# A change to a kernel

A Trainium2 kernel in raw Bass. Each change is traced through the code before it is run; then its result is given, and at the end why.

## The inputs

From the reference program:

~~~python
D_MODEL = 1024
BATCH = 1
SEQ = 256
DEPTH = 2
GRID_W = 64
CTX_LEN = 256
HEAD_DIM = 64
A_HEADS = 8
A_KV_HEADS = 2
A_WINDOW = 128
A_BLOCK = 128
B_HEADS = 8
NA_ROWS = 8
NA_COLS = 16
QA_W = A_HEADS * HEAD_DIM
KVA_W = A_KV_HEADS * HEAD_DIM
QKVB_W = B_HEADS * HEAD_DIM
EVEN_SPLITS = (QA_W, QA_W + KVA_W, QA_W + 2 * KVA_W, QA_W + 2 * KVA_W + QKVB_W, QA_W + 2 * KVA_W + 2 * QKVB_W)
EVEN_IN = QA_W + 2 * KVA_W + 3 * QKVB_W
EVEN_OUT = (A_HEADS + B_HEADS) * HEAD_DIM
C_HEADS = 16
C_Q_RANK = 384
C_KV_RANK = 256
C_NOPE = 64
C_ROPE = 32
C_V = 64
C_IN = C_Q_RANK + C_KV_RANK + C_ROPE
C_OUT = C_HEADS * C_V
Q_BLOCK = 128
D_FF = 4 * D_MODEL
N_EVEN = (DEPTH + 1) // 2
N_ODD = DEPTH // 2
ROPE_THETA = 10000.0
NORM_EPS = 1e-6
NEG_INF = -1e30
DEPTH_2 = 1
EPS = 1e-6
DN_HEADS = 4
DN_DK = 128
DN_DV = 128
DN_KEY = DN_HEADS * DN_DK
DN_VAL = DN_HEADS * DN_DV
DN_CONV = 3
CHUNK = 64
SC_WIDTH = 512
SC_CONV = 3
FN_GROUPS = 4
FN_GROUP_DIM = 128
N_BRANCH = 3
def setup_inputs(seed=0):
    out = dict(first_inputs(seed))
    for name, value in second_inputs(seed + 1).items():
        if name != "x":
            out[name + "_2"] = value
    return out
def setup_inputs(seed=0):
    import zlib
    import numpy as np
    out = dict(_drawn_inputs(seed))
    spreads = {}
    factors = {'norm_mix': 6.616,
     'a_q_norm': 8.0,
     'a_k_norm': 8.0,
     'a_sink': 8.0,
     'b_q_norm': 8.0,
     'b_k_norm': 8.0,
     'b_rpb': 8.0,
     'o_qa_norm': 8.0,
     'o_kva_norm': 6.375,
     'o_qn_nope': 8.0,
     'o_qn_rope': 8.0,
     'o_kn_nope': 8.0,
     'o_kn_rope': 8.0,
     'ctx_2': 52.552,
     'c_ctx_2': 64.0,
     'b_mod_2': 4.518,
     'norm1_g_2': 8.0,
     'dn_a_log_2': 3.57,
     'dn_dt_bias_2': 2.796,
     'dn_onorm_g_2': 200.0,
     'b_gate_2': 22.071,
     'norm2_g_2': 64.0,
     'final_g_2': 28.005,
     'w_fn_out_2': 5.574}
    for name, (base, spread) in spreads.items():
        noise = np.random.default_rng([zlib.crc32(name.encode()), seed]).standard_normal(out[name].shape)
        drawn = base * np.exp(spread * noise) if base else spread * noise
        out[name] = jnp.asarray(drawn.astype(out[name].dtype))
    for name, factor in factors.items():
        out[name] = (out[name] * factor).astype(out[name].dtype)
    return out
~~~

## The kernel

This version passes the check below. Parts that the changes do not touch are left out, as marked.

~~~python
from contextlib import ExitStack
import numpy as np
import concourse.bass as bass
from concourse import mybir
F32 = mybir.dt.float32
F32R = mybir.dt.float32r
ALU = mybir.AluOpType
ACT = mybir.ActivationFunctionType
AX = mybir.AxisListType
P = 128
D = 1024
DC = D // P
LAT = 256
TOK = 512
# ... lines 15 to 17 left out
GRID = 64
HD = 64
# ... lines 20 to 26 left out
SIDES = 2
EPS = 1e-6
MASKED = -1e30
# ... lines 30 to 36 stand in the diff
        out[name] = slice(at, at + n)
        at += n
    return out, at
PARAMS, N_PARAMS = columns(
    [("cond0", 16), ("cond2", 16), ("ada_b0", 96), ("ada_b1", 96), ("ada_b2", 96),
     ("norms0", 32), ("norms1", 32), ("norms2", 32),
     ("gain_even", 13), ("sink", 8),
# ... lines 44 to 50 stand in the diff
                    ("between", P * len(LEVELS)), ("within", P * len(LEVELS)),
# ... lines 52 to 59 left out
    for part, pos in enumerate((t // GRID, t % GRID)):
# ... lines 61 to 68 left out
def const_arrays():
    i, j = np.arange(P)[:, None], np.arange(P)[None, :]
    shared = np.zeros((P, N_SHARED), np.float32)
# ... lines 72 to 78 stand in the diff
    c0[:, C0["cos"]], c0[:, C0["sin"]] = np.tile(cos, (2, 1)), np.tile(sin, (2, 1))
    c0[:, C0["rot"]] = np.kron(np.eye(2), swap).T
    scale = HD ** 0.5
    q, k = np.arange(LAT)[:, None], np.arange(LAT)[None, :]
    window = np.where(np.abs(q - k) <= 128, 0.0, MASKED * scale)
    first = np.clip(q % GRID - 8, 0, GRID - 16)
    near = np.where((k % GRID >= first) & (k % GRID < first + 16), 0.0, MASKED * scale)
    for name, m in (("window", window), ("near", near)):
        c0[:, C0[name]] = m.reshape(2, P, LAT).transpose(1, 0, 2).reshape(P, 2 * LAT)
    c1 = np.zeros((P, N_C1), np.float32)
# ... lines 89 to 113 left out
WEIGHTS = {
# ... lines 115 to 124 left out
def build(nc, dram, out):
    with ExitStack() as ctx:
        def sb(name, *shape):
            return ctx.enter_context(nc.sbuf_tensor(name, [P, *shape], F32))
        sems = {}
        def sem(name):
            if name not in sems:
                sems[name] = ctx.enter_context(nc.semaphore(name))
            return sems[name]
# ... lines 134 to 138 left out
        ring = [sb(f"weights{r}", SLOT) for r in range(RING)]
        params = sb("params", N_PARAMS)
        shared = sb("shared", N_SHARED)
# ... lines 142 to 160 stand in the diff
            return consts[:, c0_at + s.start:c0_at + s.stop]
# ... lines 162 to 182 left out
        near = take(8, 2 * LAT)
# ... lines 184 to 197 left out
        def split_tensor(name, *shape, at=None):
# ... lines 199 to 208 left out
        w_hi = split_tensor("w_hi", PARTS, PART, P, at=parts_at)
        w_lo = split_tensor("w_lo", PARTS, PART, P, at=parts_at + PARTS * PART * P)
# ... lines 211 to 214 left out
        HID = {}
# ... lines 216 to 261 left out
        groups = {}
        opened = [0]
        closed = [0, 0]
        stream = []
        parts = []
        weights_in = [sem(f"weights_in{r}") for r in range(RING)]
        def filled(eng, tag):
            b, _, n = groups[tag]
            eng.wait_ge(psum_filled[b], n + 1)
        def drained(eng, tag):
            b, n, _ = groups[tag]
            eng.wait_ge(psum_drained[b], n + 1)
        def bank(tag):
            return banks[groups[tag][0]]
        def free(tag):
            return psum_drained[groups[tag][0]]
        def columns512(a):
            return a.rearrange("p a b -> p (a b)").rearrange("p (k c) -> p k c", c=512)
# ... lines 280 to 311 left out
        ATT = {
# ... lines 313 to 324 stand in the diff
        def q_items():
            return [dict(tag=("uq", i), rows=slice(0, MLA_QK), w=LAT, mat=k1("mean96")[0:MLA_QK, :], scale=1.0,
# ... lines 327 to 336 left out
        ROPE = {
# ... lines 338 to 349 left out
        def _(pe):
            mm = nc.tensor.matmul
            def open_group(tag, which=None):
                if which is None:
                    g = opened[0]
# ... lines 355 to 361 stand in the diff
                    groups[tag] = (b, n, closed[which % 2])
                if n:
# ... lines 364 to 371 stand in the diff
                stream.append([name, blk, None])
                pe.wait_ge(weights_in[n % RING], 16 * (n // RING + 1))
                rows, cols, _ = WEIGHTS[name]
                kc = rows // P
                return ring[n % RING][:, 0:kc * cols].rearrange("p (k c) -> p k c", c=cols)
            def release_block(tag):
                stream[-1][2] = tag
            def product(tag, kc, lhsT, rhs, rows=slice(0, P), width=TOK, before=None):
                b = open_group(tag)
                for k in range(kc):
                    if before:
                        before(k)
                    last = mm(b[rows, 0:width], lhsT(k), rhs(k), start=k == 0, stop=k == kc - 1)
                close(last, tag)
            def linear(name, act, width, before=None, tag=None, blocks=None, only=None):
                rows, cols, nb = WEIGHTS[name]
# ... lines 388 to 396 left out
            def split_linear(name, blocks, hi, lo, width, tag, before=None):
# ... lines 398 to 400 left out
                for blk in blocks:
                    stream.append([name, blk, None])
                    for mi in range(cols // P):
                        t = tag(m)
                        b = open_group(t)
                        for k0 in range(0, kc, PART):
# ... lines 407 to 409 left out
                            pe.wait_ge(sem("w_hi_ready"), q + 1)
                            pe.wait_ge(sem("w_lo_ready"), q + 1)
                            for k in range(k0, k0 + n):
# ... lines 413 to 417 left out
                                last = mm(b[:, 0:width], wl, hi(k), start=False, stop=k == kc - 1)
                            if k0 + n < kc:
                                used[0] += 1
                                last.then_inc(sem("part_used"), 1)
                                parts[-1][3] = used[0]
                        parts[-1][3] = t
                        close(last, t)
# ... lines 425 to 487 stand in the diff
                for c in range(DC):
                    pe.wait_ge(sem(f"{name}_sq"), c + 1)
                    ins = mm(b[:, 0:width], ones, sq[:, c % 2, 0:width], start=c == 0, stop=c == DC - 1)
                    if c < DC - 1:
                        ins.then_inc(sem(f"{name}_used"), 1)
                close(ins, t)
# ... lines 494 to 500 left out
            def rope(name, i):
                acts, rows, swap, _, _, _, src = ROPE[name]
# ... lines 503 to 506 left out
            def attention(name):
# ... lines 508 to 510 left out
                for i in range(n + lag + 1):
                    if i < n:
                        u = units[i]
                        t = (name, "s", i)
                        b = open_group(t)
                        ins = mm(b[:, 0:u["n"]], u["q"], u["k"], start=True, stop=u["bias"] is None)
# ... lines 517 to 524 stand in the diff
                        t = (name, "t", j)
# ... lines 526 to 531 left out
                    if i > lag:
# ... lines 533 to 538 left out
                        for kt, v in enumerate(u["v"]):
                            ins = mm(b[u["rows"], u["cols"]], v, a["probT"][j % 3][:, kt * P:(kt + 1) * P],
# ... lines 541 to 547 stand in the diff
                hi, lo = HID[f"mlp{n}"]
# ... lines 549 to 554 left out
                def down(q):
                    split_linear(f"mlp_down{n}", [2 * q, 2 * q + 1], lambda k: hi[:, (8 * q + k) % keep, :],
                                 lambda k: lo[:, (8 * q + k) % keep, :], width, lambda m: (f"mlp_down{n}", 8 * q + m),
# ... lines 558 to 569 stand in the diff
                for mi in range(4):
                    i = blk * 4 + mi
# ... lines 572 to 592 left out
            pe.wait_ge(sem("near_ready"), 1)
# ... lines 594 to 596 left out
            attention("even")
# ... lines 598 to 607 stand in the diff
                product(("cq", i), DC, lambda k: w[:, k, i * P:(i + 1) * P], lambda k: h[:, k, 0:LAT], width=LAT,
                        before=h_ready("mix1") if i == 0 else None)
            product(("ckv", 0), DC, lambda k: w[:, k, 384:512], lambda k: h[:, k, :])
            release_block(("ckv", 0))
            w = take_block("odd_in_b", 0)
            product(("ckv", 1), DC, lambda k: w[:, k, 0:P], lambda k: h[:, k, :])
            for name, n, width in (("cq", 3, LAT), ("ckv", 2, TOK)):
                t = (name, "ss")
                b = open_group(t)
                for i in range(n):
                    pe.wait_ge(sem(f"{name}_sq"), i + 1)
                    ins = mm(b[:, 0:width], ones, sq[:, i % 2, 0:width], start=i == 0, stop=i == n - 1)
                    if i < n - 1:
# ... lines 621 to 661 left out
            attention("odd")
# ... lines 663 to 672 stand in the diff
                product(("ba", t), DC, lambda k: h[:, k, t * P:(t + 1) * P], lambda k: w[:, k, :], width=16,
# ... lines 674 to 758 left out
            for s in range(4):
# ... lines 760 to 774 left out
                for d in range(2):
# ... lines 776 to 780 left out
                        heads(("S", d, s), lambda hd: KD[d][:, hs(hd)], lambda hd: VN[d][:, hs(hd)])
# ... lines 782 to 788 stand in the diff
                for hd in range(DN_HEADS):
                    ins = nc.tensor.transpose(b[:, hs(hd)], otok[:, t, hs(hd)], ident)
# ... lines 791 to 797 left out
            linear("fn_out", lambda k: fnT[:, k, :], LAT, lambda k: drained(pe, ("f2", k)))
# ... lines 799 to 806 stand in the diff
                         lambda m: ("ffn_out", m), lambda k, m: pe.wait_ge(sem("ffn_hid"), k + 1) if m == 0 else None)
            norm("final", LAT)
        def part_free(eng, q):
            if q >= PARTS:
                end = parts[q - PARTS][3]
                if isinstance(end, tuple):
# ... lines 813 to 821 stand in the diff
        def split_part(w, q):
            return w[:, q % PARTS, 0:parts[q][2] // P, :]
# ... lines 824 to 839 left out
        def _(sp):
            def load(dst, src, s):
                sp.dma_start(dst, src).then_inc(sem(s), 16)
            load(params[:, :], dram["params"], "consts_in")
            for n, (name, blk, tag) in enumerate(stream):
                if n >= RING:
# ... lines 846 to 851 stand in the diff
                size = rows // P * cols
                load(ring[n % RING][:, 0:size], dram[name][blk], f"weights_in{n % RING}")
        @block.scalar
        def _(act):
            A = nc.scalar.activation
# ... lines 857 to 873 stand in the diff
                    if c >= 2:
                        act.wait_ge(sem(f"{name}_used"), c - 1)
                    A(sq[:, c % 2, 0:width], x[:, c, 0:width], ACT.Square).then_inc(sem(f"{name}_sq"), 1)
                t = (name, "ss")
# ... lines 878 to 884 stand in the diff
                    for s in range(width // LAT):
                        act.wait_ge(sem(f"{name}_m"), c * (width // LAT) + s + 1)
# ... lines 887 to 901 stand in the diff
# ... lines 902 to 905 left out
            def item_root(name, i):
# ... lines 907 to 911 left out
                A(root[it["rows"], i % 2, 0:it["w"]], bank(t)[it["rows"], 0:it["w"]], ACT.Sqrt,
                  bias=eps[it["rows"], :]).then_inc(free(t), 1)
# ... lines 914 to 916 left out
            split = [0]
            def split_until(end):
                while split[0] < end:
                    q = split[0]
                    split[0] += 1
                    n = parts[q][0]
                    act.wait_ge(weights_in[n % RING], 16 * (n // RING + 1))
                    part_free(act, q)
                    A(split_part(w_hi, q), raw_part(q), ACT.Copy).then_inc(sem("w_hi_ready"), 1)
# ... lines 926 to 932 left out
            def mlp(name, width, func, end):
# ... lines 934 to 941 left out
                for step, i in mlp_groups(name):
# ... lines 943 to 950 left out
                    ins.then_inc(free(tag) if name == "ffn" else sem(f"{name}_relu"), 1)
# ... lines 952 to 958 left out
            def attention(name):
                a = ATT[name]
# ... lines 961 to 970 stand in the diff
# ... lines 971 to 973 left out
                        A(a["prob"][i % 4][:, 0:u["n"]], bank(t)[:, 0:u["n"]], ACT.Exp, bias=stat[:, 1, i:i + 1],
                          scale=a["scale"], accum_out=stat[:, 2, i:i + 1]).then_inc(free(t), 1)
# ... lines 976 to 983 stand in the diff
                        filled(act, t)
                        if j >= 3:
# ... lines 986 to 998 stand in the diff
# ... lines 999 to 1004 left out
# ... lines 1005 to 1011 stand in the diff
            filled(act, ("cq", 2))
            act.dma_start(x[:, :, LAT:TOK], dram["ctx2"]).then_inc(sem("ctx2_in"), 16)
            for name, n, width, rank in (("cq", 3, LAT, Q_RANK), ("ckv", 2, TOK, KV_RANK)):
                for i in range(n):
# ... lines 1016 to 1020 left out
                    A(sq[:, i % 2, 0:width], bank((name, i))[:, 0:width], ACT.Square).then_inc(sem(f"{name}_sq"), 1)
# ... lines 1022 to 1048 left out
            attention("odd")
# ... lines 1050 to 1056 stand in the diff
                drained(e, ("mlp_down1", 24 + c))
# ... lines 1058 to 1060 left out
            A(beta, gsum[:, :, 0:8], ACT.Sigmoid).then_inc(sem("gate_parts"), 1)
            A(dtmp[:, 1], dtmp[:, 1], ACT.Exp, scale=-1.0).then_inc(sem("act_chain"), 1)
            A(decay[:, 0:8], par("a_log"), ACT.Exp).then_inc(sem("gate_parts"), 1)
            act.wait_ge(sem("act_chain"), 1)
            A(dtmp[:, 2], dtmp[:, 1], ACT.Ln, bias=1.0).then_inc(sem("gate_parts"), 1)
# ... lines 1066 to 1130 left out
            for s in range(4):
                for d in range(2):
                    if s:
                        filled(act, ("o2" if SCAN[d][s - 1] < 2 else "S", d, s - 1))
                    else:
# ... lines 1136 to 1143 stand in the diff
            for i in range(24):
                split_until(min(parts_before("gate"), PART_END[("gate", i)] + PARTS))
                filled(act, ("gate", i))
                A(gates[:, i, :], bank(("gate", i))[:, 0:LAT], ACT.Sigmoid, bias=par("b_gate")[:, i:i + 1])\
                    .then_inc(free(("gate", i)), 1)
            for i in range(5):
                if i < 4:
# ... lines 1151 to 1153 left out
                    A(sq[:, i % 2, 0:LAT], onT[:, i, :], ACT.Square).then_inc(sem("on_sq"), 1)
# ... lines 1155 to 1164 left out
            norm("final", LAT, lambda e, c: drained(e, ("ffn_out", c)), None)
# ... lines 1166 to 1170 left out
        def _(dve):
            V = nc.vector
            count = [0]
            def link(ins):
# ... lines 1175 to 1193 stand in the diff
                                            in1=g[:, 8 * at:8 * at + 8, :], op0=ALU.add, op1=ALU.mult))
            def norm(name, width, n, at):
                drained(dve, (name, "ss"))
                link(V.reciprocal(root[:, 0, 0:width], root[:, 0, 0:width]))
                for c in range(DC):
                    for s in range(width // LAT):
                        cols = slice(s * LAT, (s + 1) * LAT)
                        V.scalar_tensor_tensor(out=h[:, c, cols], in0=x[:, c, cols],
                                               scalar=gains[n][:, at + c, s:s + 1], in1=root[:, 0, cols],
                                               op0=ALU.mult, op1=ALU.mult).then_inc(sem(f"{name}_m"), 1)
# ... lines 1204 to 1225 left out
            def rope(name, i):
                acts, rows, _, cos, sin, tmp, src = ROPE[name]
# ... lines 1228 to 1231 left out
                V.tensor_tensor(tmp[rows, i % 2, :], bank(t)[rows, 0:LAT], sin[rows, :], ALU.mult)\
                    .then_inc(free(t), 1)
            def attention(name):
                a = ATT[name]
                units, n = a["units"], len(a["units"])
# ... lines 1237 to 1245 stand in the diff
                        filled(dve, t)
# ... lines 1247 to 1249 left out
                        else:
# ... lines 1251 to 1258 stand in the diff
                        drained(dve, (name, "s", j))
                        if u["sink"] is not None:
                            sinks[0] += 1
                            dve.wait_ge(sem("sink_exp"), sinks[0])
                            link(V.tensor_tensor(stat[:, 2, j:j + 1], stat[:, 2, j:j + 1], stat[:, 3, j:j + 1], ALU.add))
# ... lines 1264 to 1271 stand in the diff
                        V.tensor_copy(h[:, c, 0:a["width"]], bank((name, "o", c))[:, 0:a["width"]])\
                            .then_inc(free((name, "o", c)), 1)
            split = [0]
            def split_until(end):
                while split[0] < end:
                    q = split[0]
                    split[0] += 1
                    dve.wait_ge(sem("w_hi_ready"), q + 1)
                    part_free(dve, q)
                    V.tensor_tensor(split_part(w_lo, q), raw_part(q), split_part(w_hi, q).bitcast(F32), ALU.subtract)\
                        .then_inc(sem("w_lo_ready"), 1)
# ... lines 1283 to 1306 left out
            def mlp(name, width, end, n):
# ... lines 1308 to 1314 left out
                for step, i in mlp_groups(name):
# ... lines 1316 to 1331 left out
                    else:
# ... lines 1333 to 1335 left out
                        for s in range(width // LAT):
                            cols = slice(s * LAT, (s + 1) * LAT)
                            ins = V.scalar_tensor_tensor(out=x[:, i % 8, cols], in0=bank(t)[:, cols],
                                                         scalar=mod[n][:, 40 + i % 8, s:s + 1], in1=x[:, i % 8, cols],
# ... lines 1340 to 1375 stand in the diff
            for at, (name, n, width, dst) in enumerate((("cq", 3, LAT, cq), ("ckv", 2, TOK, ckv))):
                drained(dve, (name, "ss"))
                link(V.reciprocal(root[:, at, 0:width], root[:, at, 0:width]))
                for i in range(n):
# ... lines 1380 to 1383 left out
                    V.engine_nop().then_inc(free(t), 1)
                    V.engine_nop().then_inc(sem(f"{name}_scaled"), 1)
# ... lines 1386 to 1392 left out
            for i in range(8):
# ... lines 1394 to 1396 left out
                    rope("uq", 13 + i)
# ... lines 1398 to 1409 stand in the diff
            norm("mix2", TOK, 2, 0)
            for t in range(4):
                filled(dve, ("ba", t))
                V.tensor_copy(gsum[:, t, :], bank(("ba", t))[:, 0:16]).then_inc(free(("ba", t)), 1)
# ... lines 1414 to 1561 left out
            for s in range(4):
# ... lines 1563 to 1604 left out
                for d in range(2):
                    t = SCAN[d][s]
                    if s < 3:
# ... lines 1608 to 1616 left out
                        V.engine_nop().then_inc(free(("S", d, s)), 1)
                    if t < 2:
# ... lines 1619 to 1628 stand in the diff
            for c in range(DC):
# ... lines 1630 to 1640 left out
            for at, name in ((8, "sc_out"), (16, "fn_out"), (0, "dn_out")):
                for c in range(DC):
# ... lines 1643 to 1645 left out
                    V.tensor_tensor(gates[:, at + c, :], gates[:, at + c, :], bank(t)[:, 0:LAT], ALU.mult)\
                        .then_inc(free(t), 1)
# ... lines 1648 to 1654 left out
            residual("o2", 2, 16, LAT)
# ... lines 1656 to 1662 stand in the diff
            for c in range(DC):
                V.scalar_tensor_tensor(out=h[:, c, 0:LAT], in0=x[:, c, 0:LAT], scalar=par("final_g")[:, c:c + 1],
                                       in1=root[:, 0, 0:LAT], op0=ALU.mult, op1=ALU.mult).then_inc(sem("result"), 1)
        @block.gpsimd
        def _(pool):
            def rope(name, i):
                acts, rows, _, cos, _, tmp, src = ROPE[name]
# ... lines 1670 to 1738 left out
        return np.repeat(column(v), 2, axis=1)
# ... lines 1740 to 1746 left out
        return np.stack([column(u), column(v)], axis=2).reshape(P, -1)
# ... lines 1748 to 1787 left out
    par = np.zeros((P, N_PARAMS), np.float32)
# ... lines 1789 to 1795 left out
    near = a["b_rpb"][0][:, dr, dc].reshape(8, 2, P, LAT).transpose(2, 0, 1, 3).reshape(P, 8, 2 * LAT)
# ... lines 1797 to 1799 left out
    feeds, dram = {}, {}
# ... lines 1801 to 1803 left out
        dram[name] = nc.dram_tensor(f"in_{name}", v.shape, F32, kind="ExternalInput").ap()
    out = nc.dram_tensor("out_x", (P, DC, LAT), F32, kind="ExternalOutput").ap()
    build(nc, dram, out)
    got = run_bass_kernel_spmd(nc, [feeds], core_ids=[0]).results[0]["out_x"]
    return np.ascontiguousarray(got.transpose(2, 1, 0).reshape(1, LAT, D))
~~~

## The check

Each version is built for the chip and then run in the instruction-level simulator with its race detector on. The run must end, and the outputs must be finite and agree with the reference within bounds. A version can fail by a data race, a semaphore race, a deadlock, NaN or inf, wrong values, a read of memory that it has not written, or a refusal by the build. The simulator fills memory that was never written with NaN and refuses most reads of bytes that still belong to an earlier tile.

## Change 1, to the kernel above

~~~diff
--- before.py
+++ after.py
@@ -30,7 +30,10 @@
 LEVELS = [1, 2, 4, 8, 16, 32, 64]
 PART = 8
 PARTS = 3
-MAIN_BANKS = 6
+MAIN_BANKS = 5
+ADA_BANK = 5
+SIDE_BANKS = 6
+ADA_WIDE = 32
 def columns(sizes):
     at, out = 0, {}
     for name, n in sizes:
@@ -44,7 +47,7 @@
      ("gain_cq", 3), ("gain_ckv", 2), ("gain_q96", 1), ("gain_kn", 1), ("gain_kr", 1),
      ("conv_qkv", 36), ("conv_sc", 12), ("a_log", 8), ("dt_bias", 8), ("onorm", 1),
      ("b_gate", 24), ("final_g", 8)])
-SHARED, N_SHARED = columns([("ident", P), ("ones", P), ("eps", 1), ("stack", 2)])
+SHARED, N_SHARED = columns([("ident", P), ("ones", P), ("eps", 1), ("fold", ADA_WIDE)])
 C0, N_C0 = columns([("pair", P), ("rot", P), ("cos", LAT), ("sin", LAT), ("window", 2 * LAT), ("near", 2 * LAT)])
 C1, N_C1 = columns([("pair", P), ("mean96", MLA_QK), ("rot96", MLA_QK), ("cos96", LAT), ("sin96", LAT)])
 C2, N_C2 = columns([("until0", P), ("until1", P), ("off0", P), ("off1", P), ("offT0", P), ("offT1", P),
@@ -72,7 +75,7 @@
     shared[:, SHARED["ident"]] = i == j
     shared[:, SHARED["ones"]] = 1.0
     shared[:, SHARED["eps"]] = EPS
-    shared[0:4, SHARED["stack"]] = np.tile(np.eye(2), (2, 1))
+    shared[:, SHARED["fold"]] = np.tile(np.eye(ADA_WIDE), (P // ADA_WIDE, 1))
     c0 = np.zeros((P, N_C0), np.float32)
     c0[:, C0["pair"]] = (i // HD == j // HD) / HD
     cos, sin, swap = rope_tables(HD)
@@ -142,19 +145,19 @@
         consts = sb("consts", N_C2)
         mod = [sb(f"mod{n}", 48, SIDES) for n in range(3)]
         gains = [sb(f"gains{n}", 16, SIDES) for n in range(3)]
-        cond = sb("cond", 2, DC, SIDES)
-        cond_split = ctx.enter_context(nc.sbuf_tensor("cond_split", [P, 2, DC, 2 * SIDES], F32R))
+        cond = sb("cond", 2, DC, 2 * ADA_WIDE - SIDES)
         sq = sb("sq", 2, TOK)
         root = sb("root", 2, TOK)
         stat = sb("stat", 4, 64)
-        ada_row = sb("ada_row", 1, 512)
+        ada_row = root[:, 1, :]
         banks = [ctx.enter_context(nc.psum_tensor(f"bank{b}", [P, 512], F32)) for b in range(8)]
         def par(name):
             return params[:, PARAMS[name]]
         ident = shared[:, SHARED["ident"]]
         ones = shared[:, SHARED["ones"]]
         eps = shared[:, SHARED["eps"]]
-        stack = shared[0:4, SHARED["stack"]]
+        fold = shared[:, SHARED["fold"]]
+        cond_at = slice(ADA_WIDE - SIDES, ADA_WIDE)
         c0_at, c1_at = 0, N_C0
         def k0(name):
             s = C0[name]
@@ -313,12 +316,12 @@
             "even": dict(units=even_units(), scale=HD ** -0.5, prob=prob, probT=probT, width=TOK, lag=3),
             "odd": dict(units=odd_units(), scale=MLA_QK ** -0.5, prob=prob1, probT=probT1, width=LAT, lag=3),
         }
-        ADA_ORDER = [(n, blk) for n in range(3) for blk in range(12)]
-        ADA_PARTS = 4
-        ADA_START, ADA_SPLIT = 4, 29
-        ADA_NORM = 2
-        ada_steps = [i for i in range(1, 68) if i % 5][:2 * (ADA_SPLIT - ADA_START)]
-        ada_ends = [ada_steps[2 * b + 1] for b in range(ADA_SPLIT - ADA_START)]
+        ADA_BATCHES = [(0, 0, 4), (0, 4, 12), (1, 0, 12), (2, 0, 5), (2, 5, 12)]
+        ADA_ORDER = [(batch, n, blk) for batch, (n, lo, hi) in enumerate(ADA_BATCHES) for blk in range(lo, hi)]
+        ADA_ENDS = [sum(hi - lo for _, lo, hi in ADA_BATCHES[:batch + 1]) for batch in range(len(ADA_BATCHES))]
+        ADA_START, ADA_ATT = 4, 25
+        ada_steps = [1 + 8 * j // 3 for j in range(ADA_ATT)]
+        ada_ended = {ada_steps[ADA_ENDS[batch] - ADA_START - 1]: batch for batch in (1, 2, 3)}
         def even_items():
             return [dict(tag=("even", i), rows=slice(0, P), w=TOK, mat=k0("pair"), scale=1.0,
                          outs=[(slice(0, P), par("gain_even")[:, i:i + 1], qk[:, i, :])]) for i in range(13)]
@@ -355,7 +358,7 @@
                     opened[0] += 1
                     b, n = g % MAIN_BANKS, g // MAIN_BANKS
                 else:
-                    b = MAIN_BANKS + which % 2
+                    b = SIDE_BANKS + which % 2
                     n = sum(1 for t in groups.values() if t[0] == b)
                 groups[tag] = (b, n, n)
                 if which is not None:
@@ -364,8 +367,8 @@
                     pe.wait_ge(psum_drained[b], n)
                 return banks[b]
             def close(ins, tag):
-                if groups[tag][0] >= MAIN_BANKS:
-                    closed[groups[tag][0] - MAIN_BANKS] += 1
+                if groups[tag][0] >= SIDE_BANKS:
+                    closed[groups[tag][0] - SIDE_BANKS] += 1
                 ins.then_inc(psum_filled[groups[tag][0]], 1)
             def take_block(name, blk):
                 n = len(stream)
@@ -425,63 +428,31 @@
                         m += 1
                     stream[-1][2] = len(parts)
             used = [0]
-            ada = [0, 0]
-            def ada_turn():
-                split = ada[1] < ADA_SPLIT
-                n, blk = ADA_ORDER[ada[1]]
-                ada[1] += 1
-                drained(pe, ("ada", n, blk))
-                b = open_group(("adaT", n, blk))
+            ada = [0]
+            def ada_block():
+                batch, n, blk = ADA_ORDER[ada[0]]
+                _, lo, hi = ADA_BATCHES[batch]
+                row = SIDES * (blk - lo)
+                w = take_block(f"ada{n}", blk)
+                if ada[0] == 0:
+                    pe.wait_ge(sem("cond_ready"), 2)
+                if blk == lo and batch:
+                    pe.wait_ge(sem("ada_copied"), batch)
+                window = slice(ADA_WIDE - SIDES - row, 2 * ADA_WIDE - SIDES - row)
+                for k in range(DC):
+                    strip = slice(k % 4 * ADA_WIDE, (k % 4 + 1) * ADA_WIDE)
+                    ins = mm(banks[ADA_BANK][strip, :], cond[:, n // 2, k, window], w[:, k, :],
+                             start=blk == lo and k < 4, stop=blk == hi - 1 and k >= 4)
+                ins.then_inc(sem("ada_used"), 1)
+                ada[0] += 1
+                stream[-1][2] = ("ada_used", ada[0])
+            def ada_fold(batch):
+                pe.wait_ge(sem("ada_copied"), batch + 1)
+                b = open_group(("adaT", batch))
                 for mi in range(4):
-                    if split:
-                        ins = mm(b[:, 2 * mi:2 * mi + 2], ada_row[0:4, 0, mi * P:(mi + 1) * P], stack,
-                                 start=True, stop=True)
-                        continue
-                    ins = nc.tensor.transpose(b[:, 2 * mi:2 * mi + 2], ada_row[0:2, 0, mi * P:(mi + 1) * P],
-                                              ident[0:2, 0:2])
-                close(ins, ("adaT", n, blk))
-            def ada_part():
-                n, blk = ADA_ORDER[ada[0]]
-                t = ("ada", n, blk)
-                part = len(parts) % ADA_PARTS
-                if part == 0:
-                    stream.append([f"ada{n}", blk, None])
-                    open_group(t)
-                if part == ADA_PARTS - 1 and ada[1] < ada[0]:
-                    ada_turn()
-                q = len(parts)
-                parts.append([len(stream) - 1, part * PART * P, PART * P, None])
-                pe.wait_ge(sem("w_hi_ready"), q + 1)
-                pe.wait_ge(sem("w_lo_ready"), q + 1)
-                pe.wait_ge(sem("cond_hi"), 2)
-                pe.wait_ge(sem("cond_lo"), 2)
-                last_part = part == ADA_PARTS - 1
-                for k in range(2):
-                    c = cond_split[:, n // 2, 2 * part + k, :]
-                    for w in (w_hi, w_lo):
-                        last = mm(bank(t)[0:4, :], c, columns512(w[:, q % PARTS])[:, k, :],
-                                  start=part == 0 and k == 0 and w is w_hi, stop=last_part and k == 1 and w is w_lo)
-                if last_part:
-                    close(last, t)
-                    parts[-1][3] = t
-                    stream[-1][2] = len(parts)
-                    ada[0] += 1
-                else:
-                    used[0] += 1
-                    last.then_inc(sem("part_used"), 1)
-                    parts[-1][3] = used[0]
-            def ada_step():
-                n, blk = ADA_ORDER[ada[0]]
-                w = take_block(f"ada{n}", blk)
-                pe.wait_ge(sem("cond_ready"), 1 if n < 2 else 2)
-                if ada[1] < ada[0]:
-                    ada_turn()
-                ada[0] += 1
-                b = open_group(("ada", n, blk))
-                for k in range(DC):
-                    last = mm(b[0:2, :], cond[:, n // 2, k, :], w[:, k, :], start=k == 0, stop=k == DC - 1)
-                close(last, ("ada", n, blk))
-                release_block(("ada", n, blk))
+                    ins = mm(b[:, mi * ADA_WIDE:(mi + 1) * ADA_WIDE], ada_row[:, mi * P:(mi + 1) * P], fold,
+                             start=True, stop=True)
+                close(ins, ("adaT", batch))
             def norm(name, width):
                 t = (name, "ss")
                 b = open_group(t)
@@ -517,8 +488,6 @@
                         if u["bias"] is not None:
                             ins = mm(b[:, 0:LAT], ident, u["bias"], start=False, stop=True)
                         close(ins, t)
-                    if name == "even" and i in ada_steps:
-                        ada_part()
                     if lag <= i < n + lag:
                         j = i - lag
                         u = units[j]
@@ -541,7 +510,9 @@
                                      start=kt == 0, stop=kt == len(u["v"]) - 1)
                         ins.then_inc(sem(f"{name}_pv"), 1)
                     if name == "even" and i in ada_steps:
-                        ada_part()
+                        ada_block()
+                    if name == "even" and i - 2 in ada_ended:
+                        ada_fold(ada_ended[i - 2])
             def h_ready(name):
                 return lambda k: pe.wait_ge(sem(f"{name}_h"), k + 1)
             def mlp(n, width):
@@ -558,12 +529,12 @@
                                  lambda k, m: pe.wait_ge(sem(f"mlp{n}_hid"), 8 * q + k + 1) if m == 0 else None)
                 for step, q in MLP_ORDER[n]:
                     (up if step == "up" else down)(q)
-            pe.wait_ge(sem("consts_in"), 48)
-            for part in range(ADA_START * ADA_PARTS):
-                if part == ADA_NORM * ADA_PARTS:
-                    norm("mix0", TOK)
-                ada_part()
-            ada_turn()
+            pe.wait_ge(sem("consts_in"), 32)
+            norm("mix0", TOK)
+            for _ in range(ADA_START):
+                ada_block()
+            ada_fold(0)
+            pe.wait_ge(sem("c0_in"), 16)
             items = ITEMS["even"]
             for blk in range(3):
                 w = take_block("even_in", blk)
@@ -598,10 +569,10 @@
             linear("even_out", lambda k: h[:, k, :], TOK,
                    lambda k: drained(pe, ("even", "o", k)))
             norm("mlp0", TOK)
-            ada_step()
+            ada_block()
             mlp(0, TOK)
             norm("mix1", TOK)
-            ada_step()
+            ada_block()
             pe.wait_ge(sem("c1_in"), 16)
             w = take_block("odd_in", 0)
             for i in range(3):
@@ -663,10 +634,10 @@
             linear("odd_out", lambda k: h[:, k, 0:LAT], LAT,
                    lambda k: drained(pe, ("odd", "o", k)))
             norm("mlp1", LAT)
-            ada_step()
+            ada_block()
             mlp(1, LAT)
             norm("mix2", TOK)
-            ada_step()
+            ada_block()
             pe.wait_ge(sem("c2_in"), 16)
             w = take_block("in2_ba", 0)
             for t in range(4):
@@ -782,7 +753,8 @@
                     if t < 2:
                         heads(("o2", d, s), lambda hd: attnT[:, 2 * d + t, hs(hd)], lambda hd: VN[d][:, hs(hd)])
                 if s < 3:
-                    ada_step()
+                    ada_block()
+            ada_fold(4)
             for t in range(2):
                 pe.wait_ge(sem("o_ready"), t + 1)
                 b = open_group(("oT", t))
@@ -799,8 +771,6 @@
             linear("dn_out", lambda k: onT[:, k, :], LAT, lambda k: pe.wait_ge(sem("on_ready"), k + 1))
             linear("o2", lambda k: merged[:, k, :], LAT, lambda k: pe.wait_ge(sem("merged_ready"), k + 1))
             norm("ffn", LAT)
-            while ada[1] < 36:
-                ada_turn()
             split_linear("ffn_in", range(11), lambda k: h_hi[:, k, 0:LAT], lambda k: h_lo[:, k, 0:LAT], LAT,
                          lambda m: ("ffn_in", m), lambda k, m: pe.wait_ge(sem("ffn_h"), k + 1) if m == 0 else None)
             split_linear("ffn_out", range(8), lambda k: HID["ffn"][0][:, k, :], lambda k: HID["ffn"][1][:, k, :], LAT,
@@ -813,9 +783,6 @@
                     filled(eng, end)
                 else:
                     eng.wait_ge(sem("part_used"), end)
-        def ada_parts_by(i, ahead):
-            taken = ADA_START * ADA_PARTS + 2 * sum(1 for s in ada_steps if s <= i)
-            return min(ADA_SPLIT * ADA_PARTS, taken + ahead)
         def raw_part(q):
             n, at, size, _ = parts[q]
             return ring[n % RING][:, at:at + size].rearrange("p (k c) -> p k c", c=P)
@@ -846,6 +813,8 @@
                     last = stream[n - RING][2]
                     if isinstance(last, int):
                         sp.wait_ge(sem("w_lo_ready"), last)
+                    elif last[0] == "ada_used":
+                        sp.wait_ge(sem("ada_used"), last[1])
                     else:
                         filled(sp, last)
                 rows, cols, _ = WEIGHTS[name]
@@ -857,17 +826,14 @@
             def load(dst, src, s):
                 act.dma_start(dst, src).then_inc(sem(s), 16)
             load(shared[:, :], dram["shared"], "consts_in")
-            load(consts[:, 0:N_C0], dram["c0"], "consts_in")
             load(x[:, :, 0:LAT], dram["x"], "x_in")
             load(x[:, :, LAT:TOK], dram["ctx"], "x_in")
-            load(near[:, :, :], dram["near"], "near_in")
-            load(consts[:, N_C0:N_C0 + N_C1], dram["c1"], "c1_in")
-            act.wait_ge(sem("consts_in"), 48)
+            load(consts[:, 0:N_C0], dram["c0"], "c0_in")
+            act.wait_ge(sem("consts_in"), 32)
+            act.wait_ge(sem("cond_zero"), 1)
             for n, name in enumerate(("cond0", "cond2")):
-                A(cond[:, n, :, :], par(name).rearrange("p (k s) -> p k s", s=SIDES), ACT.Silu)\
+                A(cond[:, n, :, cond_at], par(name).rearrange("p (k s) -> p k s", s=SIDES), ACT.Silu)\
                     .then_inc(sem("cond_ready"), 1)
-                act.wait_ge(sem("cond_ready"), n + 1)
-                A(cond_split[:, n, :, 0:SIDES], cond[:, n, :, :], ACT.Copy).then_inc(sem("cond_hi"), 1)
             def norm(name, width, chunk_ready, shift):
                 for c in range(DC):
                     chunk_ready(act, c)
@@ -878,7 +844,6 @@
                 filled(act, t)
                 A(root[:, 0, 0:width], bank(t)[:, 0:width], ACT.Sqrt, bias=eps, scale=1.0 / D).then_inc(free(t), 1)
                 if shift is not None:
-                    ada_step()
                     norm_shift(name, width, *shift)
             def norm_shift(name, width, n, at):
                 for c in range(DC):
@@ -887,15 +852,11 @@
                         cols = slice(s * LAT, (s + 1) * LAT)
                         ins = A(h[:, c, cols], h[:, c, cols], ACT.Identity, bias=mod[n][:, at + c, s:s + 1])
                     ins.then_inc(sem(f"{name}_h"), 1)
-            ada = [0]
-            def ada_step():
-                n, blk = ADA_ORDER[ada[0]]
-                if ada[0]:
-                    filled(act, ("adaT", *ADA_ORDER[ada[0] - 1]))
-                rows = slice(0, 4 if ada[0] < ADA_SPLIT else 2)
-                ada[0] += 1
-                filled(act, ("ada", n, blk))
-                A(ada_row[rows, 0, :], bank(("ada", n, blk))[rows, :], ACT.Copy).then_inc(free(("ada", n, blk)), 1)
+            def ada_copy(batch):
+                act.wait_ge(sem("ada_used"), ADA_ENDS[batch])
+                if batch:
+                    filled(act, ("adaT", batch - 1))
+                A(ada_row, banks[ADA_BANK][:, :], ACT.Copy).then_inc(sem("ada_copied"), 1)
             def item_square(name, i):
                 it = ITEMS[name][i]
                 filled(act, it["tag"])
@@ -961,10 +922,8 @@
                 units, n = a["units"], len(a["units"])
                 lag = a["lag"]
                 for i in range(n + lag + 1):
-                    if name == "even":
-                        if i - 1 in ada_ends:
-                            ada_step()
-                        split_until(ada_parts_by(i, 1))
+                    if name == "even" and i - 1 in ada_ended:
+                        ada_copy(ada_ended[i - 1])
                     if i < n:
                         u = units[i]
                         t = (name, "s", i)
@@ -976,8 +935,6 @@
                         if u["sink"] is not None:
                             A(stat[:, 3, i:i + 1], par("sink")[:, u["sink"]:u["sink"] + 1], ACT.Exp,
                               bias=stat[:, 1, i:i + 1]).then_inc(sem("sink_exp"), 1)
-                    if name == "even":
-                        split_until(ada_parts_by(i, 2))
                     if lag <= i < n + lag:
                         j = i - lag
                         t = (name, "t", j)
@@ -986,13 +943,14 @@
                             act.wait_ge(sem(f"{name}_pv"), j - 2)
                         w = units[j]["n"]
                         A(a["probT"][j % 3][:, 0:w], bank(t)[:, 0:w], ACT.Copy).then_inc(free(t), 1)
-            for blk in range(ADA_START):
-                if blk == ADA_NORM:
-                    norm("mix0", TOK, lambda e, c: e.wait_ge(sem("x_in"), 32), None)
-                split_until(min(ADA_START * ADA_PARTS, (blk + 1) * ADA_PARTS + 2))
-                ada_step()
+            norm("mix0", TOK, lambda e, c: e.wait_ge(sem("x_in"), 32), None)
+            ada_copy(0)
             norm_shift("mix0", TOK, 0, 0)
             for i in range(13):
+                if i == 3:
+                    load(near[:, :, :], dram["near"], "near_in")
+                if i == 6:
+                    load(consts[:, N_C0:N_C0 + N_C1], dram["c1"], "c1_in")
                 item_square("even", i)
                 if i:
                     item_root("even", i - 1)
@@ -1005,7 +963,6 @@
             attention("even")
             norm("mlp0", TOK, lambda e, c: drained(e, ("even_out", c)), None)
             split_until(split[0] + PARTS - 1)
-            ada_step()
             split_norm("mlp0", TOK, 0, 24)
             mlp("mlp0", TOK, ACT.Relu, parts_before("mlp_down0"))
             norm("mix1", TOK, lambda e, c: drained(e, ("mlp_down0", 24 + c)), (1, 0))
@@ -1050,7 +1007,6 @@
             act.dma_start(consts[:, 0:N_C2], dram["c2"]).then_inc(sem("c2_in"), 16)
             norm("mlp1", LAT, lambda e, c: drained(e, ("odd_out", c)), None)
             split_until(split[0] + PARTS - 1)
-            ada_step()
             split_norm("mlp1", LAT, 1, 24)
             mlp("mlp1", LAT, ACT.Relu, parts_before("mlp_down1"))
             def mix2_ready(e, c):
@@ -1136,8 +1092,7 @@
                         act.wait_ge(sem("TT_ready"), 8)
                         filled(act, ("tt", len(LEVELS) - 1, 3))
                     copy_out(("vn", d, s), VN[d])
-                if s < 3:
-                    ada_step()
+            ada_copy(4)
             filled(act, ("oT", 1))
             for c in range(DC):
                 A(gate_hi[:, c, :], h[:, c, 0:LAT], ACT.Copy).then_inc(sem("gate_in_hi"), 1)
@@ -1175,19 +1130,17 @@
                 count[0] += 1
                 ins.then_inc(sem("vector_chain"), 1)
                 dve.wait_ge(sem("vector_chain"), count[0])
-            ada = [0]
-            def ada_turn():
-                n, blk = ADA_ORDER[ada[0]]
-                ada[0] += 1
-                t = ("adaT", n, blk)
+            def ada_bias(batch):
+                n, lo, hi = ADA_BATCHES[batch]
+                t = ("adaT", batch)
                 filled(dve, t)
-                cols = slice(4 * blk, 4 * blk + 4)
-                V.tensor_tensor(mod[n][:, cols, :], bank(t)[:, 0:8].rearrange("p (m s) -> p m s", s=SIDES),
-                                par(f"ada_b{n}").rearrange("p (m s) -> p m s", s=SIDES)[:, cols, :], ALU.add)\
+                got = bank(t)[:, 0:4 * ADA_WIDE].rearrange("p (m b s) -> p b m s", m=4, s=SIDES)[:, 0:hi - lo, :, :]
+                at = slice(4 * lo, 4 * hi)
+                V.tensor_tensor(mod[n][:, at, :].rearrange("p (b m) s -> p b m s", m=4), got,
+                                par(f"ada_b{n}").rearrange("p (b m s) -> p b m s", m=4, s=SIDES)[:, lo:hi, :, :], ALU.add)\
                     .then_inc(free(t), 1)
+                drained(dve, t)
             def ada_gains(n, at):
-                for blk in range(4 + 6 * at):
-                    drained(dve, ("adaT", n, blk))
                 g = par(f"norms{n}").rearrange("p (m s) -> p m s", s=SIDES)
                 link(V.scalar_tensor_tensor(out=gains[n][:, 8 * at:8 * at + 8, :],
                                             in0=mod[n][:, 8 + 24 * at:16 + 24 * at, :], scalar=1.0,
@@ -1237,9 +1190,8 @@
                 sinks = [0]
                 lag = a["lag"]
                 for i in range(n + lag + 2):
-                    if name == "even":
-                        if i - 1 in ada_ends[1:]:
-                            ada_turn()
+                    if name == "even" and i - 3 in ada_ended:
+                        ada_bias(ada_ended[i - 3])
                     if i < n:
                         u = units[i]
                         t = (name, "s", i)
@@ -1251,8 +1203,6 @@
                             ins = V.tensor_scalar(stat[:, 1, i:i + 1], stat[:, 0, i:i + 1], -a["scale"],
                                                   nsink[:, u["sink"]:u["sink"] + 1], ALU.mult, ALU.min)
                         ins.then_inc(sem(f"{name}_nb"), 1)
-                    if name == "even":
-                        split_until(ada_parts_by(i, 1))
                     if 1 <= i < n + 1:
                         j = i - 1
                         u = units[j]
@@ -1264,8 +1214,6 @@
                         link(V.reciprocal(stat[:, 2, j:j + 1], stat[:, 2, j:j + 1]))
                         pr = a["prob"][j % 4][:, 0:u["n"]]
                         V.tensor_scalar(pr, pr, stat[:, 2, j:j + 1], None, ALU.mult).then_inc(sem(f"{name}_p"), 1)
-                    if name == "even":
-                        split_until(ada_parts_by(i, 2))
                     if i >= lag + 2 and units[i - lag - 2]["last"]:
                         c = units[i - lag - 2]["c"]
                         dve.wait_ge(sem(f"{name}_pv"), i - lag - 1)
@@ -1340,36 +1288,31 @@
                                                          op0=ALU.mult, op1=ALU.add)
                         ins.then_inc(free(t), 1)
             nsink = stat[:, 3, 56:64]
-            dve.wait_ge(sem("consts_in"), 48)
-            for n in range(2):
-                dve.wait_ge(sem("cond_hi"), n + 1)
-                V.tensor_tensor(cond_split[:, n, :, SIDES:], cond[:, n, :, :],
-                                cond_split[:, n, :, 0:SIDES].bitcast(F32), ALU.subtract).then_inc(sem("cond_lo"), 1)
-            split_until(ADA_START * ADA_PARTS)
-            for _ in range(ADA_START):
-                ada_turn()
+            V.memset(cond[:, :, :, :], 0.0).then_inc(sem("cond_zero"), 1)
+            dve.wait_ge(sem("consts_in"), 32)
+            ada_bias(0)
             ada_gains(0, 0)
             dve.wait_ge(sem("x_in"), 32)
             norm("mix0", TOK, 0, 0)
-            dve.wait_ge(sem("near_in"), 16)
             link(V.tensor_scalar(nsink, par("sink"), -1.0, None, ALU.mult))
-            for hd in range(8):
-                ins = V.scalar_tensor_tensor(out=near[:, hd, :], in0=near[:, hd, :], scalar=HD ** 0.5,
-                                             in1=k0("near"), op0=ALU.mult, op1=ALU.add)
-            link(ins)
-            V.engine_nop().then_inc(sem("near_ready"), 1)
             for i in range(13):
                 item_scale("even", i)
+                if i == 9:
+                    dve.wait_ge(sem("c0_in"), 16)
+                    dve.wait_ge(sem("near_in"), 16)
+                    for hd in range(8):
+                        ins = V.scalar_tensor_tensor(out=near[:, hd, :], in0=near[:, hd, :], scalar=HD ** 0.5,
+                                                     in1=k0("near"), op0=ALU.mult, op1=ALU.add)
+                    link(ins)
+                    V.engine_nop().then_inc(sem("near_ready"), 1)
             for i in range(5):
                 rope("even", i)
             attention("even")
             residual("even_out", 0, 16, TOK)
-            ada_turn()
             ada_gains(0, 1)
             split_until(split[0] + PARTS - 1)
             split_norm("mlp0", TOK, 0, 24)
             mlp("mlp0", TOK, parts_before("mlp_down0"), 0)
-            ada_turn()
             ada_gains(1, 0)
             dve.wait_ge(sem("c1_in"), 16)
             norm("mix1", TOK, 1, 0)
@@ -1398,12 +1341,10 @@
                 item_scale("uk", i)
             attention("odd")
             residual("odd_out", 1, 16, LAT)
-            ada_turn()
             ada_gains(1, 1)
             split_until(split[0] + PARTS - 1)
             split_norm("mlp1", LAT, 1, 24)
             mlp("mlp1", LAT, parts_before("mlp_down1"), 1)
-            ada_turn()
             ada_gains(2, 0)
             dve.wait_ge(sem("c2_in"), 16)
             dve.wait_ge(sem("ctx2_in"), 16)
@@ -1619,10 +1560,9 @@
                         filled(dve, ("o2", d, s))
                         link(V.tensor_tensor(otok[:, t, :], otok[:, t, :], bank(("o2", d, s))[:, :], ALU.add))
                         V.engine_nop().then_inc(free(("o2", d, s)), 1)
-                if s < 3:
-                    ada_turn()
             V.engine_nop().then_inc(sem("o_ready"), 1)
             V.engine_nop().then_inc(sem("o_ready"), 1)
+            ada_bias(4)
             for t in range(2):
                 filled(dve, ("oT", t))
                 V.tensor_copy(onT[:, :, t * P:(t + 1) * P], by_head(bank(("oT", t))[:, :])).then_inc(free(("oT", t)), 1)
@@ -1656,7 +1596,6 @@
             ada_gains(2, 1)
             split_until(split[0] + PARTS - 1)
             split_norm("ffn", LAT, 2, 24)
-            ada_turn()
             mlp("ffn", LAT, parts_before("ffn_out"), 2)
             drained(dve, ("final", "ss"))
             link(V.reciprocal(root[:, 0, 0:LAT], root[:, 0, 0:LAT]))
~~~

### Trace

1. Hunks in diff order.
 - Constants: `MAIN_BANKS` goes from 6 to 5. `ADA_BANK = 5`, `SIDE_BANKS = 6` and `ADA_WIDE = 32` are new.
 - `SHARED`: `fold` [128, 32] replaces `stack`.
 - Buffers: `cond` widens to 62 columns, `cond_split` goes, and `ada_row` becomes `root[:, 1, :]`.
 - Batch tables `ADA_BATCHES`, `ADA_ENDS`, `ada_steps` and `ada_ended` replace the part tables.
 - `open_group`/`close`: side banks are now based on `SIDE_BANKS`.
 - PE: `ada_block` and `ada_fold` replace `ada_part`, `ada_step` and `ada_turn`, with semaphores `ada_used` and `ada_copied`.
 - PE call sites: prologue, even attention, around the norms, the scan.
 - SP: a release branch on `"ada_used"`.
 - ACT: load order, `c0_in`, `cond_zero`, `ada_copy`; no ada splitting.
 - DVE: memset of `cond`, `ada_bias`, and the near bias moved into the item loop.

2. The sliding window. `window = slice(30 - row, 62 - row)` with `cond_at = slice(30, 32)`. For row 0 the slice is 30:62, and data sits at local columns 0:2. For row 8 it is 22:54, with data at 8:10. For row 22 (twelfth block) it is 8:40, with data at 22:24. All are inside 62. The other columns are zero through `V.memset(cond...)`, then `cond_zero`, then the ACT Silu, then `cond_ready` 2 before PE. Each byte has a writer before its reader.

3. Accumulation in bank 5. Strips 0, 32, 64 and 96 are each written by k and k+4. `start=blk == lo and k < 4` starts each quadrant once per batch. By the Trainium skill's PSUM page, a first matmul clears the bits of its bank in the quadrants it writes, so strip 1's start leaves strip 0 alone. Later blocks add zeros to other rows. The fold sums p%32 strips, and its four starts in one bank damage no open sum. The numbers hold.

4. Steps. `ada_steps[j] = 1 + 8*j//3`: 1, 3, 6, ..., 19 (j=7), 51 (j=19), 65 (j=24). `ADA_ENDS` = 4, 12, 24, 29, 36, so `ada_ended` = {19: 1, 51: 2, 65: 3}. The old table's `range(1, 68)` and the 64-wide `stat` suggest 64 units. PE then runs i to 67, ACT to 67 and DVE to 68. The fold at 67, copy at 66 and bias at 68 all occur. Batch 2's first block, at step 22, waits `ada_copied` 2, set by ACT at i=20. Nothing circular appears here.

5. `root[:, 1]` as `ada_row`. After `ada_copy(0)`, could ACT overwrite it in `item_root` before the fold reads it? `norm_shift("mix0")` waits `mix0_m`, which DVE issues after `ada_bias(0)`, which waits for the fold. Ordered. For batch 4, `on_sq` reads `onT`, which DVE writes after `ada_bias(4)`. Ordered.

6. `c0_in`. PE waits on it before the items. DVE's scale depends on a group that PE computes with `k0("pair")`, so it is ordered after the load. DVE waits on it again at i == 9, before near and rope. Pool's own waits are in left-out lines.

7. Does any phase need six main banks? `open_group(tag)` without `which` takes `g % MAIN_BANKS` and does `pe.wait_ge(psum_drained[b], n)`, so group g waits until group g-5 has been drained (formerly g-6).
 In attention, the order is s(i), t(i-3), s(i+1), and so on. s(i) reuses t(i-6)'s bank, drained by ACT at iteration i-3. t(i-3) reuses s(i-2)'s bank, drained by the Exp at i-2. Five are enough there.

8. The odd input projection, by hand. PE runs `product(("cq", i), ...)` for i = 0, 1, 2, then `product(("ckv", 0), ...)` and `product(("ckv", 1), ...)`. `product` calls `open_group(tag)` with no `which`, so all five are main groups. Name them G to G+4. Next comes `t = (name, "ss")`, `b = open_group(t)` for cq: group G+5, also main.
 - Before: with six banks, G+5 falls on a sixth bank, whose last user is G-1.
 - After: (G+5) % 5 = G % 5. This is the bank of ("cq", 0), so PE waits until ("cq", 0) is drained.

9. Who drains ("cq", 0)? ACT reads it with `A(sq[:, i % 2, 0:width], bank((name, i))[:, 0:width], ACT.Square).then_inc(sem(f"{name}_sq"), 1)`, which raises `cq_sq`, not `free`. On DVE: `drained(dve, (name, "ss"))`, then the reciprocal, then `for i in range(n):` with `V.engine_nop().then_inc(free(t), 1)` followed by the `_scaled` increment. The line that sets `t` is left out. It cannot be the "ss" group, since DVE has already waited for that one to drain. In a loop over the n chunks it is (name, i). So the only visible release of ("cq", 0) comes after ("cq", "ss") has been filled by PE and drained by the Sqrt.

10. The cycle. PE sits in `open_group(("cq", "ss"))` waiting for `psum_drained` of the bank of ("cq", 0). DVE sits in `drained(dve, ("cq", "ss"))`. ACT squares cq 0 and 1, and from there depends on PE's progress with the sums. No engine moves. Could another main group in between shift the bank number? The printed PE lines between hold only two products, a release and a `take_block`; an extra group would only make the reuse come sooner. Could the counter be satisfied by another increment? The wait is for all G//5 + 1 earlier groups of that bank, and ("cq", 0) is the last of them.
 In the former code the ckv "ss" group (G+6) reused ("cq", 0)'s bank, but by then the cq sum was complete and DVE could drain it. That agrees with the old code passing.

11. Remaining places. SP: `last[0] == "ada_used"` with cumulative counts 1 to 36 on a PE-only increment is sound. Batch 4 has seven blocks (four around norms, three in the scan), ending at 36 before `ada_copy(4)`. `residual("o2", 2, 16, LAT)` follows `ada_bias(4)`. `parts_before` is in left-out lines; nothing printed refers to a removed name.

12. Weighing. The ada rewrite itself closes on windows, quadrants, orderings and counts. Giving bank 5 to ada leaves five main banks, while the odd projection holds five products undrained and then opens a sixth group whose completion is what frees the first. This stall is met on every schedule, in the second layer, before any output is stored. The forecast is a hang.

Verdict before the run: it deadlocks (chance of passing: 4 in 100).

### Result

The version deadlocked.

~~~text
DeadlockException: Deadlock detected!
simulate(): machine quiescent with 18 timeline(s) still parked — deadlock:
  core 0 I-11194: parked on SemWait { wait: SyncWait { sync_type: semaphore, id: 144, ant_name: Some("cq_used"), wait_mode: sem_ge_imm, wait_value: Some(1), wait_reg: None }, receive_overhead_ns: 8 }
  core 0 I-14277: parked on SemWait { wait: SyncWait { sync_type: semaphore, id: 111, ant_name: Some("psum_drained3"), wait_mode: sem_ge_imm, wait_value: Some(48), wait_reg: None }, receive_overhead_ns: 7 }
  core 0 I-16985: parked on SemWait { wait: SyncWait { sync_type: semaphore, id: 100, ant_name: Some("psum_filled0"), wait_mode: sem_ge_imm, wait_value: Some(50), wait_reg: None }, receive_overhead_ns: 8 }
[cut]
~~~

## Trying a fix

Steps 8 to 10 found it. `cq_used` 1 is likely ACT before its third square; `psum_drained3` 48 is likely DVE's `drained` on ("cq", "ss"), `psum_filled0` 50 likely Pool. PE's line is cut. The sums need banks outside the five; the idle side banks have them.

~~~diff
--- before.py
+++ after.py
@@ -585,5 +585,5 @@
             for name, n, width in (("cq", 3, LAT), ("ckv", 2, TOK)):
                 t = (name, "ss")
-                b = open_group(t)
+                b = open_group(t, n)
                 for i in range(n):
                     pe.wait_ge(sem(f"{name}_sq"), i + 1)
~~~

With `which` 3 and 2 the two sums open on banks 7 and 6, so neither waits for a product. `open_group` counts every earlier side group, and `filled`, `drained` and `free` take bank and count from `groups`, so later side groups stay in step. The next main group waits only for ("cq", 0), which DVE can now free. The risk is a later left-out phase, such as the scan, that needs six main banks; this hang would have hidden it. Chance of passing: 66 in 100.

The patched version passed the check.

The patched version passed, with no change to the sums; it was not run on a chip. This confirms that moving both sums off the main rotation cures the fault; nothing of change 1 is given up. "Idle side banks" was a guess: any other side groups open in left-out lines. The ("ckv", "ss") move was not tested alone. By the printed lines it could stay main, since by then ("cq", "ss") is filled and DVE can free ("cq", 0).

## Why change 1 failed

The deciding rule comes from the code: a main group takes `g % MAIN_BANKS` and waits until the earlier groups of that bank are drained. In the passing kernel, six main banks gave the cq sum the one bank that the five products did not hold.

A chip would hang too (not run): these are the program's own semaphore waits, and the Trainium skill's page "Debugging Trainium Hangs" names unsatisfiable waits as a cause.

The trace in hindsight. The forecast of a hang was right. Steps 8 to 10 decided it, and they hold. Step 9 rested on an unprinted line for `t`, and the result agrees with its reading.

Step 4 guessed 64 units. Step 7 left out the "o" groups, whose opening is not printed, and the groups that `ada_fold` opens in the same main rotation. Just after the folds at i = 21 and 53 its reuse pairs are therefore not exact: s(22), for example, reuses the bank of s(20), and not that of t(16), if the "o" groups are side groups; if they are main too, the pairs may differ again.

The patched version passed with only one line changed, so the windows, batch counts, `root` reuse and load order met no objection in the simulator.

To carry over. When a change shrinks a rotating set of PSUM banks, count at each place how many groups stay undrained together, and check whether the next group opened is itself needed before the oldest of them can be released.
